# A change to a kernel

A Trainium2 kernel in raw Bass. Each change is traced through the code before it is run; then its result is given, and at the end why.

## The inputs

From the reference program:

~~~python
D_MODEL = 1024
BATCH = 1
SEQ = 1024
DEPTH = 1
CHUNK = 64
Q_BLOCK = 128
SPARSE_Q_BLOCK = 64
D_MIX = D_MODEL
A_HEADS = 4
A_QK_DIM = 64
A_V_DIM = 2 * A_QK_DIM
A_WIDTH = A_HEADS * A_V_DIM
A_QK_WIDTH = A_HEADS * 2 * A_QK_DIM
B_HEADS = 8
B_HEAD_DIM = 64
B_WIDTH = B_HEADS * B_HEAD_DIM
IDX_HEADS = 4
IDX_DIM = 64
TOPK_MAX = 256
N_BUCKETS = 32
MAX_DISTANCE = 128
N_BIAS_HEADS = A_HEADS + B_HEADS
EPS = 1e-6
SPLIT_SIZES = (A_QK_WIDTH, A_QK_WIDTH, A_WIDTH, A_WIDTH,
               B_WIDTH, B_WIDTH, B_WIDTH, B_WIDTH,
               IDX_HEADS * IDX_DIM, IDX_DIM, IDX_HEADS)
D_IN_PROJ = sum(SPLIT_SIZES)
kernel_name = "hybrid_diffattn_dsa_streaming_block"
_drawn_inputs = setup_inputs
def setup_inputs(seed: int = 0) -> dict:
    key = jax.random.key(seed)
    ks = jax.random.split(key, 12)
    f32 = jnp.float32
    x = jax.random.normal(ks[0], (BATCH, SEQ, D_MODEL), f32)
    norm_w = 1.0 + 0.01 * jax.random.normal(ks[1], (DEPTH, D_MODEL), f32)
    w_in = jax.random.normal(ks[2], (DEPTH, D_MODEL, D_IN_PROJ), f32) * D_MODEL ** -0.5
    w_out = jax.random.normal(ks[3], (DEPTH, D_MIX, D_MODEL), f32) * D_MIX ** -0.5
    lambda_q1 = 0.1 * jax.random.normal(ks[4], (DEPTH, A_QK_DIM), f32)
    lambda_k1 = 0.1 * jax.random.normal(ks[5], (DEPTH, A_QK_DIM), f32)
    lambda_q2 = 0.1 * jax.random.normal(ks[6], (DEPTH, A_QK_DIM), f32)
    lambda_k2 = 0.1 * jax.random.normal(ks[7], (DEPTH, A_QK_DIM), f32)
    subln_w = 1.0 + 0.01 * jax.random.normal(ks[8], (DEPTH, A_V_DIM), f32)
    rel_bias = 0.5 * jax.random.normal(ks[9], (N_BUCKETS, N_BIAS_HEADS), f32)
    final_norm_w = 1.0 + 0.01 * jax.random.normal(ks[10], (D_MODEL,), f32)
    return {"x": x, "norm_w": norm_w, "w_in": w_in, "w_out": w_out,
            "lambda_q1": lambda_q1, "lambda_k1": lambda_k1,
            "lambda_q2": lambda_q2, "lambda_k2": lambda_k2,
            "subln_w": subln_w, "rel_bias": rel_bias, "final_norm_w": final_norm_w}
def setup_inputs(seed=0):
    import zlib
    import numpy as np
    out = dict(_drawn_inputs(seed))
    spreads = {}
    factors = {'norm_w': 6.452,
     'lambda_k1': 5.597,
     'lambda_q2': 5.953,
     'subln_w': 8.0,
     'final_norm_w': 5.843}
    for name, (base, spread) in spreads.items():
        noise = np.random.default_rng([zlib.crc32(name.encode()), seed]).standard_normal(out[name].shape)
        drawn = base * np.exp(spread * noise) if base else spread * noise
        out[name] = __import__('jax').numpy.asarray(drawn.astype(out[name].dtype))
    for name, factor in factors.items():
        out[name] = (out[name] * factor).astype(out[name].dtype)
    return out
~~~

## The kernel

This version passes the check below. Parts that the changes do not touch are left out, as marked.

~~~python
import math
import concourse.bass as bass
import numpy as np
from concourse import mybir
SEQ, D_MODEL = 1024, 1024
P = 128
CHUNK = 64
TILES = SEQ // P
DB = D_MODEL // P
WIDTH = 512
HALF = 512
HEAD = 64
BLOCKS = WIDTH // P
# ... lines 14 to 50 left out
def build(nc, x, norm_w, w_in, w_out, lambda_q1, lambda_k1, lambda_q2, lambda_k2, subln_w,
# ... lines 52 to 55 left out
    def place(name, shape, dt, at=None):
        size = int(np.prod(shape[1:])) * (2 if dt == bf16 else 4)
        if at is None:
            at = top[0]
            top[0] += (size + 31) // 32 * 32
        return nc.alloc_sbuf_tensor_at(name, shape, dt, offset=at), at
    big_hi, big_hi_at = place("big_hi", [P, DB, SEQ], f32r)
    big_lo, big_lo_at = place("big_lo", [P, DB, SEQ], f32r)
    qT, qT_at = place("qT", [P, BLOCKS, SEQ], f32)
    kT, kT_at = place("kT", [P, BLOCKS, SEQ], f32)
# ... lines 66 to 73 left out
    score, _ = place("score", [P, max(total, TILES * WIDTH)], f32)
    mixB, _ = place("mixB", [P, BLOCKS, SEQ], f32, at=score_at)
# ... lines 76 to 80 left out
    w_lo, _ = place("w_lo", [P, SW, WIDTH], f32r)
    ident, _ = place("ident", [P, P], f32)
    subln, _ = place("subln", [P, P], f32)
    o_tmp, o_tmp_at = place("o_tmp", [P, 4, P], f32)
    sq_junk, _ = place("sq_junk", [P, P], bf16)
    nw, _ = place("nw", [P, DB], f32)
    probs_x, probs_x_at = place("probs_x", [P, 1, SEQ], f32)
    iw, _ = place("iw", [P, TILES * IDX_HEADS], f32)
    small, _ = place("small", [P, 128], f32)
    top8, _ = place("top8", [P, TILES - SEL0, 8], f32)
# ... lines 91 to 93 left out
    qT_r, _ = place("qT_r", [P, BLOCKS, SEQ], f32r, at=qT_at)
    kT_r, _ = place("kT_r", [P, BLOCKS, SEQ], f32r, at=kT_at)
# ... lines 96 to 103 left out
    q_part, _ = place("q_part", [HEAD, HALF], f32r, at=o_tmp_at)
    biasA_hi, biasA_hi_at = place("biasA_hi", [P, A_HEADS, BAND], f32r)
    near_low, _ = place("near_low", [P, 4, BAND], f32, at=biasA_hi_at)
    near_high, _ = place("near_high", [P, 3, BAND], f32)
    NEAR = 7
    biasA_lo, _ = place("biasA_lo", [P, A_HEADS, BAND], f32r, at=bias_at)
    ident_r, _ = place("ident_r", [P, P], f32r)
    k1_low = [place(f"k1_zero_low{b}", [P, SEQ], f32r)[0] for b in range(2)]
    wf_raw, _ = place("wf_raw", [P, 2, WIDTH], f32, at=probs_at + ROW)
    wf_hi, _ = place("wf_hi", [P, 2, WIDTH], f32r, at=probs_at + 3 * ROW)
# ... lines 114 to 120 stand in the diff
    widx_hi, _ = place("widx_hi", [P, DB, IDX_COLS], f32r, at=mixA_at)
    widx_lo, _ = place("widx_lo", [P, DB, IDX_COLS], f32r, at=bias_at)
    iqT, _ = place("iqT", [P, 2, SEQ], f32, at=v_at)
    ikT, _ = place("ikT", [P, SEQ], f32, at=v_at + 8192)
    iwT, _ = place("iwT", [IDX_HEADS, SEQ], f32, at=mask_at)
    relu, _ = place("relu", [P, RELUS, SEQ], f32, at=probs_at)
    table, _ = place("table", [BUCKETS, A_HEADS + B_HEADS], f32, at=probs_at)
    nw8, _ = place("nw8", [DB, P], f32, at=probs_at + 8192)
    sel, _ = place("sel", [BUCKETS, RELS], f32, at=probs_at + 64)
    band, _ = place("band", [A_HEADS + B_HEADS, RELS], f32, at=v_at + 12288)
    mx_hi, _ = place("mx_hi", [P, 2, DB, P], f32r, at=qT_at)
    mx_lo, _ = place("mx_lo", [P, 2, DB, P], f32r, at=qT_at + 8192)
    xres, _ = place("xres", [P, 2, D_MODEL], f32, at=kT_at)
    fw, _ = place("fw", [P, D_MODEL], f32, at=kT_at + 8192)
    y, _ = place("y", [P, 2, D_MODEL], f32, at=v_at)
    y_out, _ = place("y_out", [P, 2, D_MODEL], f32, at=v_at + 8192)
    y_junk, _ = place("y_junk", [P, D_MODEL], bf16, at=kT_at + 12288)
# ... lines 138 to 145 left out
    rsum = small[:, 28:36]
    rinv = small[:, 36:44]
# ... lines 148 to 157 left out
    ctx = ExitStack()
    with ctx:
        def sem(name):
# ... lines 161 to 166 stand in the diff
        def pair(n):
            return psum[:, n * 2 * HALF:(n + 1) * 2 * HALF]
        x_loaded = [sem(f"x_loaded{t}") for t in range(TILES)]
# ... lines 170 to 219 left out
        exp_done = sem("exp_done")
        combined = sem("combined")
        t_ready = sem("t_ready")
# ... lines 223 to 231 stand in the diff
        kh_copied = [sem(f"kh_copied{r}") for r in range(2)]
        split = sem("split")
        rootA = sem("rootA")
# ... lines 235 to 250 left out
        dve_own = sem("dve_own")
        pool_own = sem("pool_own")
        GROUPS = [(IDX_COL, IDX_COLS, "T")]
# ... lines 254 to 257 left out
        before = [0] + [6 + 8 * g for g in range(9)]
        moved = [0] + [n - 6 for n in before[1:]]
        A_GROUPS, B_GROUPS = range(1, 5), range(5, 9)
        CHUNKS = len(GROUPS) * DB
# ... lines 262 to 266 left out
        STEPS = BLOCKS * TILES
        def place_of(ph, s):
            return s // TILES, ORDER[ph][s % TILES]
        quads = {}
        n = 0
        for ph in range(2):
            for s in range(STEPS):
                nb = place_of(ph, s)[1] + 1
# ... lines 275 to 277 left out
                        quads[ph, s].append((n, m, j, min(4, nb - j)))
                        n += 1
        def probs_of(ph, s, m):
# ... lines 281 to 287 stand in the diff
            need = 1 if place_of(u // (2 * STEPS), u // 2 % STEPS)[1] < HALF // P else 2
            first = min(range(S_BANKS[u // (2 * STEPS)] - need + 1), key=lambda k: (max(last[k:k + need]), k))
            score_bank[u], bank_free[u] = first, max(last[first:first + need])
# ... lines 291 to 296 left out
        for q in range(n):
            mover[q] = 1 if q in short else 0
            moves[q] = sum(mover[k] == mover[q] for k in range(q + 1))
        def wait_moved(q):
            nc.tensor.wait_ge(t_moved[mover[q]], moves[q])
        def bank_user(n):
            return max(u for u in range(4 * STEPS)
                       if score_bank[u] <= n < score_bank[u] + (1 if place_of(1, u // 2 % STEPS)[1] < HALF // P else 2))
# ... lines 305 to 310 left out
        def h_bank(n):
            return bank(n if n < DB else 3 + n % DB % 3)
        def idx_cols(half, c):
            return slice(HALF // 2 if half == 0 and c < 2 else half * HALF, (half + 1) * HALF)
        def column_block(t):
            return divmod(t, 2)
        def wait_chunk_used(eng, n):
            g, d = divmod(n, DB)
            if d == DB - 1:
                eng.wait_ge(bank_ready, before[g + 1])
            elif g == Q_GROUP and d % 2 == 1:
# ... lines 322 to 330 left out
        def w_staged(n):
# ... lines 332 to 334 left out
            return w_raw[:, r, :] if n < CHUNKS or r == 0 else w_tail[:, r - 1, :]
# ... lines 336 to 339 left out
        def wait_loaded(eng, n):
            if n in FILLS:
                eng.wait_ge(wf_loaded[n % 2], 16 * ((n - Q0) // 2 + 1))
            else:
                eng.wait_ge(w_loaded[n % SW], 16 * sum(k % SW == n % SW and k not in FILLS for k in range(n + 1)))
# ... lines 345 to 348 left out
        near_units = [2 * s + m for s in range(STEPS) for m in range(2) if place_of(1, s)[1] >= SEL0]
        near_of = {u: k for k, u in enumerate(near_units)}
# ... lines 351 to 355 left out
        def last_step(t):
            return (BLOCKS - 1) * TILES + ORDER[1].index(t)
# ... lines 358 to 362 left out
            return 2 * t + len(pieces(t)) - 1
        def y_bank(t, p, width):
            return bank(4 + 2 * (t % 2) + p)[:, 0:width] if p < 2 else bank(0)[:, 0:width]
# ... lines 366 to 371 stand in the diff
        def _(sp):
            def load_x(t):
                sp.dma_start(xs[:, t, :], x[0, t * P:(t + 1) * P, :]).then_inc(x_loaded[t], 16)
            def load_chunk(n):
                if n in (Q0 + 2, Q0 + 3):
                    wait_split(sp, n - 1)
                elif n == Q0 + 5:
                    wait_split(sp, Q0 + 3)
                elif n >= SW and n not in FILLS:
                    wait_split(sp, same_slot(n))
                if n // DB == Q_GROUP:
                    c, h = divmod(n - Q0, 2)
                    c0 = GROUPS[Q_GROUP][0] + c * P
                    src = w_in[0, h * HALF:(h + 1) * HALF, c0:c0 + P].rearrange("(d p) c -> p d c", p=P)
                    into = wf_loaded[n % 2] if n in FILLS else w_loaded[n % SW]
                    sp.dma_start(w_staged(n).rearrange("p (d c) -> p d c", c=P), src).then_inc(into, 16)
                    return
                if n < CHUNKS:
                    c0, cols, _ = GROUPS[n // DB]
                    d = n % DB
                    src = w_in[0, d * P:(d + 1) * P, c0:c0 + cols]
                else:
                    d, half = divmod(n - CHUNKS, 2)
                    cols = WIDTH
                    src = w_out[0, d * P:(d + 1) * P, half * WIDTH:(half + 1) * WIDTH]
                sp.dma_start(w_staged(n)[:, 0:cols], src).then_inc(w_loaded[n % SW], 16)
            for t in range(TILES):
                load_x(t)
                if t == TILES // 2 - 1:
                    for n in range(SW):
                        load_chunk(n)
            for n in range(SW, DB):
                load_chunk(n)
            sp.dma_start(table[:, :], rel_bias).then_inc(table_loaded, 16)
            sp.dma_start(sel[:, :], selector).then_inc(table_loaded, 16)
            sp.dma_start(subln[:, :], subln_w.to_broadcast([P, P])).then_inc(consts_loaded, 16)
            for k, row in enumerate((lambda_q1, lambda_k1, lambda_q2, lambda_k2)):
                sp.dma_start(lam4[:, k, :], row.to_broadcast([P, HEAD])).then_inc(consts_loaded, 16)
            for n in range(DB, DB + SW):
                load_chunk(n)
            nh = A_HEADS + B_HEADS
            sp.wait_ge(band_out, 1)
            sp.dma_start(bass.AP(compact, 0, [[RELS, nh], [1, RELS]]), band[:, :]).then_inc(band_stored, 16)
            sp.wait_ge(band_stored, 16)
            sp.dma_start(bass.AP(scratch, 0, [[nh * RELS, P], [1, nh * RELS]]),
                         bass.AP(compact, 0, [[0, P], [1, nh * RELS]])).then_inc(band_stored, 16)
            sp.wait_ge(band_stored, 32)
            def load_bias(h):
                sp.dma_start(bias[:, h, :],
                             bass.AP(scratch, h * RELS + P - 1, [[nh * RELS - 1, P], [1, BAND]])
                             ).then_inc(bias_loaded, 16)
            def copy_keys(ph, b):
                _, k0, k1 = stacks[ph][b % 2]
                sp.wait_ge(kh_made, ph * BLOCKS + b + 1)
                sp.dma_start(k0[HEAD:P, :].bitcast(f32), k0[0:HEAD, :].bitcast(f32)).then_inc(kh_copied[b % 2], 16)
                sp.dma_start(k1[0:HEAD, :].bitcast(f32), k1[HEAD:P, :].bitcast(f32)).then_inc(kh_copied[b % 2], 16)
            sp.wait_ge(bank_ready, before[1])
            for h in range(A_HEADS):
                load_bias(h)
            for n in range(DB + SW, Q0 - 2):
                load_chunk(n)
            load_chunk(Q0)
            load_chunk(Q0 + 1)
            load_chunk(Q0 - 2)
            load_chunk(Q0 - 1)
            copy_keys(0, 0)
            copy_keys(0, 1)
            load_chunk(Q0 + 2)
            copy_keys(0, 2)
            load_chunk(Q0 + 3)
            copy_keys(0, 3)
            sp.wait_ge(s_ready, units_before(0, BLOCKS - 1))
            for n in range(Q0 + 4, Q0 + 4 + SW):
                load_chunk(n)
            for h in range(A_HEADS, nh):
                load_bias(h)
            for n in range(Q0 + 4 + SW, CHUNKS):
                load_chunk(n)
            copy_keys(1, 0)
            load_chunk(CHUNKS)
# ... lines 452 to 462 stand in the diff
                         ).then_inc(fw_loaded, 16)
            for t in range(TILES + 1):
                if t < TILES:
                    if t >= 2:
                        sp.wait_ge(y_summed, 2 * t - 2)
                    sp.dma_start(xres[:, t % 2, :], x[0, t * P:(t + 1) * P, :]
                                 ).then_inc(xres_loaded[t % 2], 16)
                if t >= 1:
                    sp.wait_ge(y_scaled[1], t)
                    sp.dma_start(out[0, (t - 1) * P:t * P, CUT:D_MODEL], y_out[:, (t - 1) % 2, CUT:D_MODEL]
                                 ).then_inc(stored[(t - 1) % 2], 16)
            sp.wait_ge(stored[0], 16 * TILES)
            sp.wait_ge(stored[1], 16 * TILES)
        @block.gpsimd
        def _(pool):
# ... lines 478 to 482 left out
            link(pool.memset(ident[:, :], 0.0))
            pool.affine_select(out=ident[:, :], in_=ident[:, :], compare_op=ALU.not_equal, fill=1.0,
                               base=0, pattern=[[-1, P]], channel_multiplier=1).then_inc(consts_made, 1)
            for tile in k1_low:
                pool.memset(tile[0:HEAD, :].bitcast(f32), 0.0)
            pool.wait_ge(x_rstd, 3)
            pool.tensor_scalar(xs[:, 2, :], xs[:, 2, :], rstd[:, 2:3], 0.0, ALU.mult, ALU.add
# ... lines 490 to 496 left out
            def rounded(out, src):
                return pool.tensor_scalar(out, src, 1.0, 0.0, ALU.mult, ALU.add)
            def rest(out, src, high):
                return pool.tensor_tensor(out, src, high.bitcast(f32), ALU.subtract)
            def split_q(ph, b, half):
                c = slice(half * HALF, (half + 1) * HALF)
                q1, k0, _ = stacks[ph][b % 2]
                part = q_part[:, :] if b == 0 else k0[0:HEAD, c]
                link(rounded(q1[HEAD:P, c], qT[HEAD:P, b, c]))
                link(rest(q1[0:HEAD, c], qT[HEAD:P, b, c], q1[HEAD:P, c]))
                link(rounded(part, qT[0:HEAD, b, c]))
                link(rest(qT_r[HEAD:P, b, c], qT[0:HEAD, b, c], part))
                ins = rounded(qT_r[0:HEAD, b, c], qT[0:HEAD, b, c])
                if half == 1:
                    ins.then_inc(split, 1)
                    pool.wait_ge(split, ph * BLOCKS + b + 1)
                else:
                    link(ins)
            def split_k(ph, b, half):
                c = slice(half * HALF, (half + 1) * HALF)
                _, k0, k1 = stacks[ph][b % 2]
                link(rounded(k0[0:HEAD, c], kT[0:HEAD, b, c]))
                link(rounded(k1[HEAD:P, c], kT[HEAD:P, b, c]))
                link(rest(k1_low[b % 2][HEAD:P, c], kT[HEAD:P, b, c], k1[HEAD:P, c]))
                link(rest(kT_r[0:HEAD, b, c], kT[0:HEAD, b, c], k0[0:HEAD, c]))
                ins = pool.memset(kT_r[HEAD:P, b, c].bitcast(f32), 0.0)
                if half == 1:
                    ins.then_inc(kh_made, 1)
                    pool.wait_ge(kh_made, ph * BLOCKS + b + 1)
# ... lines 526 to 564 left out
            for s in range(STEPS):
# ... lines 566 to 569 left out
                pool.wait_ge(o_moved, s + 1)
                pool.tensor_tensor(g, g, o_tmp[:, s % 4, :], ALU.mult).then_inc(o_gated, 1)
# ... lines 572 to 580 left out
                elif s == 14:
                    low(Q0 + 3)
                elif s == STEPS - 4:
                    low(Q0 + 4)
            pool.wait_ge(consts_loaded, 16 * 5)
            link(pool.tensor_scalar(subln[:, :], subln[:, :], 1.0 - LAMBDA_INIT, 0.0, ALU.mult, ALU.add))
            for n in range(Q0 + 5, B_GROUPS[-1] * DB):
                low(n)
                if n // DB in B_GROUPS[1:3] and n % 4 == 2:
# ... lines 590 to 594 left out
                    for s in steps:
                        b, i = place_of(0, s)
                        g = mixA[:, i, b * P:(b + 1) * P]
                        ins = pool.tensor_scalar(g, g, rA[:, s:s + 1], 0.0, ALU.mult, ALU.add)
                    link(ins)
                    for s in steps:
                        b, i = place_of(0, s)
                        g = mixA[:, i, b * P:(b + 1) * P]
                        pool.tensor_tensor(g, g, subln[:, :], ALU.mult).then_inc(mixA_done, 1)
            project_low(1)
            def w_out_parts(n):
                d, half = divmod(n - CHUNKS, 2)
                dst = slice(half * WIDTH, (half + 1) * WIDTH)
                wait_loaded(pool, n)
                pool.tensor_scalar(big_hi[:, d, dst], w_staged(n), 1.0, 0.0, ALU.mult, ALU.add
                                   ).then_inc(wout_hi, 1)
                pool.wait_ge(wout_hi, n - CHUNKS + 1)
                pool.tensor_tensor(big_lo[:, d, dst], w_staged(n),
                                   big_hi[:, d, dst].bitcast(f32), ALU.subtract).then_inc(w_lo_made, 1)
            def near(k):
                s, m = divmod(near_units[k], 2)
                b, i = place_of(1, s)
# ... lines 617 to 630 left out
            for s in range(STEPS):
                b, piece = divmod(s, TILES)
                near_through(NEAR + sum(u < 2 * s for u in near_units))
                if b < 3 and piece < 4:
                    pool.wait_ge(near_made, ahead[0])
                    split_part(1, b + 1, piece)
                elif (b, piece) in OUT_TIMES:
                    n = CHUNKS + OUT_TIMES.index((b, piece))
                    w_out_parts(n)
                    wait_split(pool, n)
            pool.wait_ge(s_ready, 4 * STEPS)
# ... lines 642 to 648 stand in the diff
                pool.tensor_tensor(lo, src, hi.bitcast(f32), ALU.subtract).then_inc(mixBT_split, 1)
            mixB_parts(0)
            for n in range(LATE, CHUNKS + 2 * DB):
# ... lines 652 to 655 left out
        def _(act):
# ... lines 657 to 666 left out
            def high_h(n):
                half, d = divmod(n, DB)
# ... lines 669 to 688 left out
            act.activation(nw[:, :], bank(7)[:, 0:DB], ACT.Copy).then_inc(nw_moved, 1)
# ... lines 690 to 711 left out
            def move(g):
                kind = GROUPS[g][2]
# ... lines 714 to 770 left out
            def move_ik(twin):
                act.wait_ge(bank_ready, 1)
                act.activation(ikT[twin * HEAD:(twin + 1) * HEAD, 0:HALF],
                               bank(IDX_BANKS[0][0])[0:HEAD, :], ACT.Copy).then_inc(idx_moved, 1)
# ... lines 775 to 801 left out
            def exp(ph, s, m):
# ... lines 803 to 813 left out
                act.activation(probs_of(ph, s, m)[:, 0:length], score_of(u, 0, length), ACT.Exp,
                               bias=negmax[:, u % 4:u % 4 + 1], scale=-1.0,
                               accum_out=rsum[:, u % 8:u % 8 + 1]).then_inc(exp_done, 1)
# ... lines 817 to 824 left out
            def finish(s):
                if s >= 1:
                    act.wait_ge(o_squared, s)
                act.wait_ge(o_moved, s + 1)
# ... lines 829 to 832 left out
            for s in range(STEPS + 2):
                qs = quads[0, s - 1] if 1 <= s <= STEPS else []
# ... lines 835 to 864 left out
            for s in range(STEPS + 1):
                qs = quads[1, s - 1] if s >= 1 else []
# ... lines 867 to 901 left out
        def _(pe):
# ... lines 903 to 917 left out
            pe.transpose(bank(7)[:, 0:DB], nw8[:, :], ident[0:DB, 0:DB]).then_inc(nw_turned, 1)
# ... lines 919 to 1039 left out
            def project(g):
                c0, cols, kind = GROUPS[g]
                for d in range(DB):
# ... lines 1043 to 1045 left out
                    for t in range(8):
                        if d == 0 and g == A_GROUPS[0]:
                            pe.wait_ge(idx_relu, (TILES - SEL0) * IDX_HEADS - 3 + t // 2)
                        elif d == 0 and g == B_GROUPS[1]:
                            if t < FILL_BANK:
                                pe.wait_ge(bank_moved, moved[g - 1] + 4 + t + 1)
                            elif t == O_BANK:
                                pe.wait_ge(o_moved, STEPS)
# ... lines 1054 to 1106 left out
            def scores(ph, s, m):
# ... lines 1108 to 1113 left out
                if bank_free[u] >= 0:
                    pe.wait_ge(exp_done, bank_free[u] + 1)
                if s % TILES == 0 and m == 0:
                    pe.wait_ge(kh_made, ph * BLOCKS + b + 1)
                    pe.wait_ge(kh_copied[b % 2], 32 * (ph * BLOCKS // 2 + b // 2 + 1))
                    pe.wait_ge(split, ph * BLOCKS + b + 1)
# ... lines 1120 to 1137 left out
            def turn(ph, s, quad):
                q, m, j, nj = quad
                if ph == 0:
                    pe.wait_ge(combined, s + 1)
                else:
                    pe.wait_ge(exp_done, (STEPS + s) * 2 + m + 1)
                if q >= 2:
                    wait_moved(q - 2)
                p = probs_of(ph, s, m)
                for k in range(nj):
                    ins = pe.transpose(bank(T_BANK + q % 2)[:, k * P:(k + 1) * P],
                                       p[:, (j + k) * P:(j + k + 1) * P], ident[:, :])
                ins.then_inc(t_ready, 1)
            def weigh(s, quad):
                q, m, j, nj = quad
                b, i = place_of(0, s)
                if j == 0 and s >= 1:
                    pe.wait_ge(o_moved, s)
                wait_moved(q)
                for k in range(nj):
                    ins = pe.matmul(bank(O_BANK)[:, 0:P], probsT[0][:, q % 4, k * P:(k + 1) * P],
                                    v[:, j + k, b * P:(b + 1) * P], start=(j + k == 0), stop=(j + k == i))
                ins.then_inc(pv_done, 1)
            def weigh_heads(s, first, second):
                b, i = place_of(1, s)
                j, nj = first[2:]
                if j == 0:
                    pe.wait_ge(o_moved, STEPS + s)
                wait_moved(first[0])
                wait_moved(second[0])
                for k in range(nj):
                    for q, m, _, _ in (first, second):
                        cols = slice(b * P + m * HEAD, b * P + (m + 1) * HEAD)
                        ins = pe.matmul(bank(O_BANK)[m * HEAD:(m + 1) * HEAD, 0:P], v[:, j + k, cols],
                                        probsT[1][:, q % 4, k * P:(k + 1) * P],
# ... lines 1173 to 1183 stand in the diff
                else:
                    pe.wait_ge(mixT_lo, t - 1)
                for c in range(4):
                    ins = pe.transpose(bank(2 * t % 4)[:, c * P:(c + 1) * P], mixA[:, t, c * P:(c + 1) * P],
                                       ident[:, :])
                ins.then_inc(mixT_ready, 1)
            def attend_all():
                scores(0, 0, 0)
                scores(0, 0, 1)
                for s in range(STEPS + 1):
                    t = s - 1
                    qs = quads[0, t] if t >= 0 else []
# ... lines 1196 to 1199 left out
                    if s == STEPS:
                        pe.wait_ge(exp_done, 2 * STEPS)
                        rest_of_query(Q0 + 4, 0)
                    for quad in qs[0:2]:
                        turn(0, t, quad)
# ... lines 1205 to 1210 left out
                    for quad in qs:
                        weigh(t, quad)
            FIRST_TURNS = 10
            def attend_chosen():
                scores(1, 0, 0)
                scores(1, 0, 1)
# ... lines 1217 to 1224 stand in the diff
                    if s == 0:
# ... lines 1226 to 1241 stand in the diff
                    elif s == STEPS:
                        turn_mix(1)
                    for k in range(0, len(qs), 2):
                        weigh_heads(t, qs[k], qs[k + 1])
# ... lines 1246 to 1250 left out
            for t in range(TILES):
                if 2 <= t + 1 < TILES:
                    turn_mix(t + 1)
# ... lines 1254 to 1260 stand in the diff
                        pe.wait_ge(y_summed, 2 * (t - 2) + half + 1)
                    cols = slice(c0, c1)
                    o = y_bank(t, half, c1 - c0)
                    for e in range(DB):
                        if t == 0:
                            wait_split(pe, CHUNKS + 2 * e + half)
                        if e == BLOCKS and half == 0:
                            pe.wait_ge(mixBT_split, t + 1)
                        for k, (a, w) in enumerate(((mx_hi, big_hi), (mx_hi, big_lo), (mx_lo, big_hi))):
# ... lines 1270 to 1273 left out
        def _(dve):
            own = [0]
            def link(ins):
                own[0] += 1
                ins.then_inc(dve_own, 1)
                dve.wait_ge(dve_own, own[0])
            def inverse_root(root, var, done, a):
                link(dve.reciprocal(root, root))
                link(dve.scalar_tensor_tensor(out=a, in0=root, scalar=-0.5, in1=root, op0=ALU.mult, op1=ALU.mult))
                link(dve.tensor_tensor(a, a, var, ALU.mult))
                ins = dve.scalar_tensor_tensor(out=root, in0=a, scalar=1.5, in1=root, op0=ALU.add, op1=ALU.mult)
# ... lines 1285 to 1289 left out
            def low_h(n):
                half, d = divmod(n, DB)
                cols = slice(half * HALF, (half + 1) * HALF)
                dve.wait_ge(hT_hi, n + 1)
                dve.scalar_tensor_tensor(out=big_lo[:, d, cols], in0=h_bank(n), scalar=nw[:, d:d + 1],
                                         in1=big_hi[:, d, cols].bitcast(f32), op0=ALU.mult,
# ... lines 1296 to 1298 left out
            def refine(root, half_var, done):
                link(dve.reciprocal(root, root))
                link(dve.scalar_tensor_tensor(out=t_a[:, 0:1], in0=root, scalar=half_var, in1=root, op0=ALU.mult,
                                              op1=ALU.mult))
                dve.scalar_tensor_tensor(out=root, in0=t_a[:, 0:1], scalar=1.5, in1=root, op0=ALU.add, op1=ALU.mult
                                         ).then_inc(done, 1)
            def norm_one(t):
                dve.wait_ge(x_squared, t + 1)
                dve.tensor_scalar(varx[:, t:t + 1], ssx[:, t:t + 1], -0.5 / D_MODEL, -0.5 * EPS, ALU.mult, ALU.add
# ... lines 1308 to 1312 left out
            def variance(t):
                dve.wait_ge(x_squared, t + 2)
                dve.tensor_scalar(varx[:, t:t + 2], ssx[:, t:t + 2], 1.0 / D_MODEL, EPS, ALU.mult, ALU.add
# ... lines 1316 to 1321 left out
            def scale_x(t, cols=slice(0, D_MODEL)):
                dve.tensor_scalar(xs[:, t, cols], xs[:, t, cols], rstd[:, t:t + 1], None, ALU.mult
# ... lines 1324 to 1346 left out
            def move_iwT(half):
# ... lines 1348 to 1350 left out
                dve.tensor_scalar(iwT[:, cols], o, IDX_SCALE, None, ALU.mult).then_inc(iwT_moved, 1)
# ... lines 1352 to 1398 left out
            dve.tensor_copy(band[:, :], bank(2)[0:nh, P:P + RELS]).then_inc(band_out, 1)
# ... lines 1400 to 1406 left out
            for twin in range(2):
                dve.tensor_copy(ikT[twin * HEAD:(twin + 1) * HEAD, HALF:SEQ],
                                bank(IDX_BANKS[1][0])[0:HEAD, :]).then_inc(ik_moved, 1)
            for n in range(6, EARLY):
                add_idx(n)
            move_iw(range(TILES // 2, TILES), bank(5), 2)
# ... lines 1413 to 1415 left out
            for m in range(2):
                link(dve.tensor_tensor(lam4[:, 2 * m, :], lam4[:, 2 * m, :], lam4[:, 2 * m + 1, :], ALU.mult))
# ... lines 1418 to 1426 left out
            def later(ins):
                own[0] += 1
                ins.then_inc(dve_own, 1)
                return own[0]
            far_done, inverted, factor_done = {}, {}, {}
            def far_min(ph, s, m):
                i = place_of(ph, s)[1]
# ... lines 1434 to 1439 left out
                elif far:
                    least = farmin[:, u % 4:u % 4 + 1]
                    o = score_of(u, 0, far)
                    far_done[u] = later(dve.tensor_tensor_reduce(
                        out=o, in0=o, in1=mask[:, score_off[i]:score_off[i] + far], scale=1.0,
                        scalar=UNSEEN_MIN, op0=ALU.add, op1=ALU.min, accum_out=least))
            def soften(ph, s, m):
                b, i = place_of(ph, s)
# ... lines 1448 to 1452 left out
                if u in far_done:
                    dve.wait_ge(dve_own, far_done[u])
                    least = farmin[:, u % 4:u % 4 + 1]
                o = score_of(u, length - w, length)
                if u >= 4:
                    dve.wait_ge(exp_done, u - 3)
# ... lines 1459 to 1463 left out
                dve.tensor_tensor_reduce(out=o, in0=o, in1=added, scale=1.0,
                                         scalar=least, op0=ALU.add, op1=ALU.min,
                                         accum_out=negmax[:, u % 4:u % 4 + 1]).then_inc(max_ready, 1)
# ... lines 1467 to 1473 stand in the diff
                        dve.wait_ge(t_ready, q + 1)
                        if q >= 4:
                            dve.wait_ge(pv_done, q - 3)
                        dve.tensor_copy(probsT[ph][:, q % 4, 0:nj * P], bank(T_BANK + q % 2)[:, 0:nj * P]
                                        ).then_inc(t_moved[1], 1)
            def factor(s):
                c = 2 * s % 8
                dve.wait_ge(dve_own, inverted[0, s])
                factor_done[s] = later(dve.scalar_tensor_tensor(
                    out=comb_c[:, s % 2:s % 2 + 1], in0=rsum[:, c:c + 1], scalar=neglam,
                    in1=rinv[:, c + 1:c + 2], op0=ALU.mult, op1=ALU.mult))
            def combine(s):
                dve.wait_ge(dve_own, factor_done[s])
                length = P * (place_of(0, s)[1] + 1)
                p1, p2 = (probs_of(0, s, m)[:, 0:length] for m in range(2))
                dve.scalar_tensor_tensor(out=p1, in0=p2, scalar=comb_c[:, s % 2:s % 2 + 1], in1=p1,
                                         op0=ALU.mult, op1=ALU.add).then_inc(combined, 1)
            def finishA(s):
# ... lines 1492 to 1495 left out
                dve.tensor_scalar(o_tmp[:, s % 4, :], bank(O_BANK)[:, 0:P],
                                  rinv[:, 2 * s % 8:2 * s % 8 + 1], None, ALU.mult).then_inc(o_moved, 1)
# ... lines 1498 to 1505 left out
            for s in range(STEPS):
# ... lines 1507 to 1510 left out
                invert(0, s)
# ... lines 1512 to 1519 left out
            link(dve.tensor_scalar(ssA, ssA, 1.0 / P, EPS, ALU.mult, ALU.add))
# ... lines 1521 to 1528 left out
            select(1, SEL0 + 1, TILES - 2, done=range(SEL0 + 1, TILES - 2))
            select(1, TILES - 1)
# ... lines 1531 to 1554 stand in the diff
                                  bank(2 * t % 4)[:, :].rearrange("p (c q) -> p c q", q=P),
                                  mx_hi[:, t % 2, 0:BLOCKS, :].bitcast(f32), ALU.subtract
                                  ).then_inc(mixT_lo, 1)
# ... lines 1558 to 1560 left out
            soften(1, 0, 0)
            far_min(1, 0, 1)
            soften(1, 0, 1)
# ... lines 1564 to 1583 stand in the diff
                if t >= 1:
                    k = t - 1
                    dve.wait_ge(xres_loaded[k % 2], 16 * (k // 2 + 1))
# ... lines 1587 to 1591 left out
                    for p, (c0, c1) in enumerate(pieces(k)):
# ... lines 1593 to 1601 left out
                        dve.tensor_tensor(y_out[:, k % 2, c0:c1], y[:, k % 2, c0:c1], fw[:, c0:c1], ALU.mult
                                          ).then_inc(y_weighed, 1)
                        dve.wait_ge(y_squared, q + 1)
                        if p == 0:
                            link(dve.tensor_scalar(halfvar0, ssA[:, q:q + 1], -0.5 / D_MODEL, -0.5 * EPS, ALU.mult,
                                                   ALU.add))
                            dve.tensor_scalar(t_a[:, 1:2], ssA[:, q:q + 1], 1.0 / D_MODEL, EPS, ALU.mult, ALU.add
                                              ).then_inc(y_var, 1)
                        elif q < n:
                            link(dve.scalar_tensor_tensor(out=halfvar0, in0=ssA[:, q:q + 1], scalar=-0.5 / D_MODEL,
                                                          in1=halfvar0, op0=ALU.mult, op1=ALU.add))
                            dve.wait_ge(y_var, q - k)
                            dve.scalar_tensor_tensor(out=t_a[:, 1:2], in0=ssA[:, q:q + 1], scalar=1.0 / D_MODEL,
                                                     in1=t_a[:, 1:2], op0=ALU.mult, op1=ALU.add
                                                     ).then_inc(y_var, 1)
                    link(dve.scalar_tensor_tensor(out=halfvar, in0=ssA[:, n:n + 1], scalar=-0.5 / D_MODEL,
                                                  in1=halfvar0, op0=ALU.mult, op1=ALU.add))
# ... lines 1619 to 1623 left out
                    dve.tensor_scalar(rest_of_row, rest_of_row, rstd[:, k:k + 1], None, ALU.mult
# ... lines 1625 to 1627 left out
def kernel(**inputs):
# ... lines 1629 to 1636 left out
    for name, a in arrays.items():
        args.append(nc.dram_tensor(name, a.shape, f32, kind="ExternalInput").ap())
    args.append(nc.dram_tensor("out_y", (1, SEQ, D_MODEL), f32, kind="ExternalOutput").ap())
# ... lines 1640 to 1642 left out
~~~

## The check

Each version is built for the chip and then run in the instruction-level simulator with its race detector on. The run must end, and the outputs must be finite and agree with the reference within bounds. A version can fail by a data race, a semaphore race, a deadlock, NaN or inf, wrong values, a read of memory that it has not written, or a refusal by the build. The simulator fills memory that was never written with NaN and refuses most reads of bytes that still belong to an earlier tile. The race detector takes semaphore waits and drains, with what follows from them, as order. Queue order serves between TensorE's matmuls and transposes, except in the row-tile case below; on another engine it does not order a compute instruction's write after an earlier compute instruction's read, whatever the distance. It also counts as data races, when nothing orders them, two engines on one PSUM bank and 32-partition quadrant, reads included; two matmuls from different row tiles of one tiling mode into one bank and quadrant; and two Pool instructions in which different Q7 cores both read or both write the same 16 partitions, the cores being counted from each operand's start partition. A wait on an engine's compute instruction covers its earlier compute instructions. Most reads of SBUF or PSUM bytes last written under another tensor's name are refused, padding included.

## Change 1, to the kernel above

~~~diff
--- before.py
+++ after.py
@@ -114,7 +114,7 @@
     wf_lo, _ = place("wf_lo", [P, 2, WIDTH], f32r, at=probs_x_at)
     assert top[0] <= nc.sbuf_usable_end, (top[0], nc.sbuf_usable_end)
     w_tail, _ = place("w_tail", [P, 2, WIDTH], f32, at=w_hi_at + 2 * ROW)
-    shares, _ = place("shares", [P, 2, HEAD], f32, at=o_tmp_at)
+    shares, _ = place("shares", [P, 4, P], f32, at=o_tmp_at)
     lam4, _ = place("lam4", [P, 4, HEAD], f32, at=mask_at + 4096)
     xs, _ = place("xs", [P, TILES, D_MODEL], f32, at=qT_at)
     x_junk, _ = place("x_junk", [P, D_MODEL], bf16, at=probs_at + 12 * 1024)
@@ -161,6 +161,7 @@
             return ctx.enter_context(nc.semaphore(name))
         psum = ctx.enter_context(nc.psum_tensor("psum", [P, 8 * HALF], f32))
         scratch = nc.dram_tensor("bias_scratch", [P * (A_HEADS + B_HEADS) * RELS], f32, kind="Internal")
+        sum_rows = nc.dram_tensor("sum_rows", [4 * 2 * P], f32, kind="Internal")
         compact = nc.dram_tensor("bias_row", [(A_HEADS + B_HEADS) * RELS], f32, kind="Internal")
         def bank(n):
             return psum[:, n * HALF:(n + 1) * HALF]
@@ -223,9 +224,10 @@
         t_moved = [sem("t_moved_act"), sem("t_moved_dve")]
         pv_done = sem("pv_done")
         o_moved = sem("o_moved")
-        shares_made = sem("shares_made")
-        shares_turned = sem("shares_turned")
-        gate_scaled = sem("gate_scaled")
+        sums_inverted = sem("sums_inverted")
+        shares_stored = sem("shares_stored")
+        shares_loaded = sem("shares_loaded")
+        mixB_scaled = sem("mixB_scaled")
         o_squared = sem("o_squared")
         o_gated = sem("o_gated")
         kh_made = sem("kh_made")
@@ -281,7 +283,7 @@
             if ph == 1:
                 return probs[:, (2 * s + m) % 4, :]
             return probs[:, s % 2 if m == 0 else 2, :]
-        S_BANKS, BACK_BANK, O_BANK, T_BANK = (4, 4), 4, 5, 6
+        S_BANKS, O_BANK, T_BANK = (4, 5), 5, 6
         score_bank, bank_free = {}, {}
         last = [-1] * S_BANKS[1]
         for u in range(4 * STEPS):
@@ -366,6 +368,7 @@
         REST_AHEAD = 2
         OUT_TIMES = [(0, 4), (1, 4), (1, 6), (2, 4), (2, 6)] + [(3, piece) for piece in range(7)]
         LATE = CHUNKS + len(OUT_TIMES)
+        SHARE_LAG = 4
         WARM_TURNS, BETWEEN = 36, (4, 5)
         block = ctx.enter_context(nc.Block())
         @block.sync
@@ -452,11 +455,34 @@
             wait_chunk_used(sp, CHUNKS - 1)
             load_chunk(CHUNKS + 1)
             load_chunk(CHUNKS + 2)
-            for b in range(1, BLOCKS):
-                copy_keys(1, b)
-                for n in range(CHUNKS + 3 + (0, 1, 3)[b - 1], CHUNKS + 3 + (1, 3, 6)[b - 1]):
-                    load_chunk(n)
-            for n in range(CHUNKS + 9, CHUNKS + 2 * DB):
+            def store_sums(s):
+                c = 2 * s % 8
+                sp.wait_ge(sums_inverted, s + 1)
+                if s >= 4:
+                    sp.wait_ge(shares_loaded, 32 * (s - 3))
+                sp.dma_start(bass.AP(sum_rows, s % 4 * 2 * P, [[1, P], [P, 2]]), rinv[:, c:c + 2]
+                             ).then_inc(shares_stored, 16)
+            def load_shares(s):
+                sp.wait_ge(shares_stored, 16 * (s + 1))
+                if s >= 4:
+                    sp.wait_ge(mixB_scaled, s - 3)
+                for m in range(2):
+                    sp.dma_start(shares[m * HEAD:(m + 1) * HEAD, s % 4, :],
+                                 bass.AP(sum_rows, (s % 4 * 2 + m) * P, [[0, HEAD], [1, P]])
+                                 ).then_inc(shares_loaded, 16)
+            for s in range(STEPS):
+                b, piece = divmod(s, TILES)
+                store_sums(s)
+                if s >= 1:
+                    load_shares(s - 1)
+                if piece == 5 and b + 1 < BLOCKS:
+                    copy_keys(1, b + 1)
+                for k, (after, split_at) in enumerate(OUT_TIMES):
+                    if s == after * TILES + split_at + 2:
+                        load_chunk(CHUNKS + 3 + k)
+            load_shares(STEPS - 1)
+            for n in range(CHUNKS + 3 + sum(b * TILES + piece + 2 < STEPS for b, piece in OUT_TIMES),
+                           CHUNKS + 2 * DB):
                 load_chunk(n)
             sp.wait_ge(s_ready, 4 * STEPS)
             sp.dma_start(fw[:, :], final_norm_w.rearrange("(o n) -> o n", o=1).to_broadcast([P, D_MODEL])
@@ -642,7 +668,7 @@
             def mixB_parts(t):
                 hi, lo = mx_hi[:, t % 2, BLOCKS:DB, :], mx_lo[:, t % 2, BLOCKS:DB, :]
                 src = mixB[:, :, t * P:(t + 1) * P]
-                pool.wait_ge(o_moved, STEPS + last_step(t) + 1)
+                pool.wait_ge(mixB_scaled, last_step(t) + 1)
                 if t >= 2:
                     pool.wait_ge(y_ready, 2 * t - 2)
                 link(pool.tensor_scalar(hi, src, 1.0, 0.0, ALU.mult, ALU.add))
@@ -1173,11 +1199,6 @@
                                         start=(j + k == 0), stop=(j + k == i))
                         if k == nj - 1:
                             ins.then_inc(pv_done, 1)
-            def turn_shares(s):
-                pe.wait_ge(shares_made, s + 1)
-                pe.wait_ge(gate_scaled, s)
-                pe.transpose(bank(BACK_BANK)[:, 0:P], shares.rearrange("p m d -> p (m d)"), ident[:, :]
-                             ).then_inc(shares_turned, 1)
             def turn_mix(t):
                 if t < 2:
                     pe.wait_ge(exp_done, bank_user(2 * t % 4) + 1)
@@ -1217,8 +1238,7 @@
                 for s in range(STEPS + 1):
                     t = s - 1
                     qs = quads[1, t] if t >= 0 else []
-                    long = len(qs) == 4
-                    for quad in qs[0:1 if long else 2]:
+                    for quad in qs[0:2]:
                         turn(1, t, quad)
                     if s + 1 < STEPS:
                         scores(1, s + 1, 0)
@@ -1226,16 +1246,10 @@
                         pe.wait_ge(bank_moved, moved[B_GROUPS[-1] + 1])
                         for _ in range(FIRST_TURNS):
                             pe.transpose(bank(T_BANK + 1)[:, 0:P], ident[:, :], ident[:, :])
-                    if long:
-                        turn(1, t, qs[1])
-                    elif qs:
-                        turn_shares(t)
                     if s + 1 < STEPS:
                         scores(1, s + 1, 1)
-                    if long:
-                        turn(1, t, qs[2])
-                        turn_shares(t)
-                        turn(1, t, qs[3])
+                    for quad in qs[2:4]:
+                        turn(1, t, quad)
                     if s == STEPS - 1:
                         pe.wait_ge(mixA_done, STEPS)
                         turn_mix(0)
@@ -1254,7 +1268,7 @@
                 pe.wait_ge(mixT_lo, t + 1)
                 for half, (c0, c1) in enumerate(pieces(t)):
                     if t == 0 and half == 0:
-                        pe.wait_ge(gate_scaled, STEPS)
+                        pe.wait_ge(exp_done, bank_user(4) + 1)
                     elif t == 0:
                         pe.wait_ge(o_moved, 2 * STEPS)
                     if t >= 2 and half < 2:
@@ -1467,7 +1481,12 @@
             def invert(ph, s):
                 c = 2 * s % 8
                 dve.wait_ge(exp_done, 2 * (ph * STEPS + s) + 2)
-                inverted[ph, s] = later(dve.reciprocal(rinv[:, c:c + 2], rsum[:, c:c + 2]))
+                if ph == 0:
+                    inverted[ph, s] = later(dve.reciprocal(rinv[:, c:c + 2], rsum[:, c:c + 2]))
+                    return
+                if s >= 4:
+                    dve.wait_ge(shares_stored, 16 * (s - 3))
+                dve.reciprocal(rinv[:, c:c + 2], rsum[:, c:c + 2]).then_inc(sums_inverted, 1)
             def turned(ph, quads):
                 for q, m, j, nj in quads:
                     if mover[q] == 1:
@@ -1531,24 +1550,17 @@
             last_score = score[:, score_off[TILES - 1]:score_off[TILES - 1] + SEQ]
             dve.tensor_scalar(mask[:, score_off[TILES - 1]:score_off[TILES - 1] + SEQ], last_score, TAKEN, MASKED,
                               ALU.not_equal, ALU.mult).then_inc(last_mask_made, 1)
-            def share(s):
-                c = 2 * s % 8
-                dve.wait_ge(dve_own, inverted[1, s])
-                if s >= 1:
-                    dve.wait_ge(shares_turned, s)
-                dve.tensor_copy(shares[:, :, :], rinv[:, c:c + 2].unsqueeze(2).broadcast_to([P, 2, HEAD])
-                                ).then_inc(shares_made, 1)
-            def scale_gate(s):
-                b, i = place_of(1, s)
-                g = mixB[:, b, i * P:(i + 1) * P]
-                dve.wait_ge(shares_turned, s + 1)
-                dve.tensor_tensor(g, bank(BACK_BANK)[:, 0:P], g, ALU.mult).then_inc(gate_scaled, 1)
             def finishB(s):
                 b, i = place_of(1, s)
                 g = mixB[:, b, i * P:(i + 1) * P]
-                dve.wait_ge(gate_scaled, s + 1)
                 dve.wait_ge(pv_done, quads_through(1, s))
                 dve.tensor_tensor(g, bank(O_BANK)[:, 0:P], g, ALU.mult).then_inc(o_moved, 1)
+            def scale_mix(s):
+                b, i = place_of(1, s)
+                g = mixB[:, b, i * P:(i + 1) * P]
+                dve.wait_ge(o_moved, STEPS + s + 1)
+                dve.wait_ge(shares_loaded, 32 * (s + 1))
+                dve.tensor_tensor(g, g, shares[:, s % 4, :], ALU.mult).then_inc(mixB_scaled, 1)
             def mix_low(t):
                 dve.wait_ge(mixT_hi, t + 1)
                 dve.tensor_tensor(mx_lo[:, t % 2, 0:BLOCKS, :],
@@ -1564,20 +1576,26 @@
             dve.wait_ge(bank_moved, moved[9])
             for s in range(STEPS + 2):
                 qs = quads[1, s - 1] if 1 <= s <= STEPS else []
-                if 1 <= s <= STEPS:
-                    invert(1, s - 1)
-                    share(s - 1)
+                few = len(qs) == 2
+                if s >= SHARE_LAG and not few:
+                    scale_mix(s - SHARE_LAG)
                 if s >= 2:
                     finishB(s - 2)
                 turned(1, qs)
+                if qs and not few:
+                    invert(1, s - 1)
                 if s + 1 < STEPS:
                     for m in range(2):
                         far_min(1, s + 1, m)
                         soften(1, s + 1, m)
-                if 1 <= s <= STEPS:
-                    scale_gate(s - 1)
+                if few:
+                    invert(1, s - 1)
+                    if s >= SHARE_LAG:
+                        scale_mix(s - SHARE_LAG)
                 if STEPS - 1 <= s <= STEPS:
                     mix_low(s - STEPS + 1)
+            for s in range(STEPS + 2 - SHARE_LAG, STEPS):
+                scale_mix(s)
             for t in range(TILES + 1):
                 if 2 <= t < TILES:
                     mix_low(t)
~~~

### Trace

1. The diff in order.
   - `shares` grows from `[P, 2, HEAD]` to `[P, 4, P]` at `o_tmp_at`.
   - The DRAM tensor `sum_rows`, 1024 floats, is new.
   - Semaphores `shares_made`, `shares_turned` and `gate_scaled` go. `sums_inverted`, `shares_stored`, `shares_loaded` and `mixB_scaled` come.
   - `S_BANKS` becomes (4, 5) and `BACK_BANK` goes, so bank 4 takes phase 1 scores.
   - `SHARE_LAG = 4` is new.
   - SP gains `store_sums` and `load_shares`. Key copies and w_out loads move into its 32-trip loop.
   - `mixB_parts` waits on `mixB_scaled`.
   - PE loses `turn_shares`, its turns are regrouped, and the y wait changes to `exp_done`.
   - `invert` for phase 1 increments `sums_inverted`.
   - `share` and `scale_gate` are replaced by `scale_mix` after `finishB`, and the DVE loop is rearranged.

2. Space and names. `shares` takes 4*128*4 = 2048 bytes per partition, exactly the size of `o_tmp` `[P, 4, P]`, so it stays inside that region. `q_part` on the same bytes is 512*4 = 2048.
   Could a phase 0 `o_tmp` read or a phase 1 `q_part` access still be pending when `load_shares(0)` writes? The chain is `shares_stored`, then `sums_inverted` 1, then `exp_done` 2*32+2 = 66. Those exps need phase 1 scores, and PE waits `split` at 5 for them. The pool increment behind `split` comes after the block 0 parts and the phase 0 gating. That chain closes it.
   The two DMAs write partitions 0-63 and 64-127 of slot s%4, all 128 columns, under the name `shares`. `scale_mix` reads exactly these.

3. DRAM indexing. `store_sums(s)` writes address s%4*256 + p + 128*m from `rinv[p, c+m]`. `load_shares` reads row s%4*2+m, 128 contiguous floats, repeated over 64 partitions with step 0. Partition m*64+d, column q thus receives 1/sum of head m at query q. The phase 1 output in bank 5 has partitions m*64.. for head m and columns for queries, so the factor matches. The largest address is 3*256+255 = 1023, inside 1024. The two-element inner step of 128 gives one descriptor per element, 256 in all, far below 65,535 per engine. The source repeat is allowed by the Trainium skill's DMA rules.

4. DVE order and counts. SHARE_LAG is 4. Trips s=4..33 call `scale_mix(s-4)`, covering 0..29, by the first branch or the `few` branch. At s=33 `qs` is empty, `few` is false, and 29 is scaled. The tail `range(30, 32)` covers 30 and 31.
   `invert(1, s-1)` runs once on each of trips 1..32, in either branch. `finishB(s-2)` covers 0..31. At s=4 `scale_mix(0)` needs `o_moved` 33, which `finishB(0)` gave on trip 2. `mixB_scaled` follows step order, so `last_step(t)+1` fits `mixB_parts`.

5. Could SP and DVE block each other? `scale_mix(k)` on trip k+4 needs load k, which SP issues after `store_sums(k+1)`. That needs `invert(1, k+1)` on trip k+2, earlier on DVE. `load_shares(k)` waits `mixB_scaled` k-3, met by `scale_mix(k-4)` on trip k. `invert(1, s)` with s=4 waits for `shares_stored` 16, from store 0. On SP, `copy_keys(1, 1)` stands at s=5, while pool makes those keys on pieces 2 and 3. W_out loads stand two steps after the matching pool split. The last one, (3, 6), would fall at s=32 and is left to the tail: 11 in the loop, so the tail starts at CHUNKS+14. No cycle appears in the printed lines.

6. Bank 4. Every phase 1 score unit is recorded in `score_bank` and `bank_free` over five banks, and PE waits `exp_done` before reuse. The first y use of bank 4 waits `exp_done` for `bank_user(4)`. `turn_mix` waits on the users of banks 0 and 2. The removed transposes were the other users of bank 4, so the change of owner closes.

7. The reuse of `rinv` and `sum_rows`. For s=4, DVE overwrites the columns of step 0 after `shares_stored` reaches 16, and SP overwrites row group 0 after `shares_loaded` reaches 32. These give the intended distances only if 16 means store 0 finished and 32 means both loads of step 0 finished. The next step takes that up.

8. What can meet `shares_stored` >= 16? SP's first trips:
   - s=0: wait `sums_inverted` 1, issue store 0 (+16).
   - s=1: wait `sums_inverted` 2, issue store 1 (+16 on the same semaphore). Then `load_shares(0)` waits `shares_stored` 16.
   
   Is store 1 ordered after completion of store 0? `store_sums(1)` has no wait on `shares_stored`, since its only extra wait starts at s=4 and is on `shares_loaded`. DVE's `invert(1, 1)` waits only `exp_done`, also without a `shares_stored` wait. So both stores can be in flight when SP stands at the wait for 16.
   The Trainium skill's DMA page says a stream's completion is not FIFO per issuing engine, and that with two DMAs in flight on one semaphore the later one's engine completions can fill the earlier one's count. The value 16 can come from increments of store 1 while store 0's bytes are still landing. Load 0 would then read `sum_rows` rows 0 and 1 unordered with their write.

9. Does a later wait repair it? Middle trip s=10: store 10 waits `shares_loaded` 32*7, that is load 6, and `load_shares(9)` waits 160. Load 6 gives at most that stores up to about 7 are done; stores 9 and 10 are again in flight together, so the wait for 160 is ambiguous. Last trip s=31: store 31 precedes the wait for 16*31 in the same way. Only `load_shares(31)`, waiting for all 512, is unambiguous.

10. The same question for `shares_loaded`. Load 0 (two DMAs, 32) is issued on SP's trip 1 and load 1 (another 32) on trip 2, with no wait on `shares_loaded` between. `scale_mix(0)` on DVE waits 32, and increments of load 1 can supply part of it. Four trips of lag make it unlikely in time but add no ordering edge. The neighbouring streams show the contrast: `xres_loaded[t % 2]`, `stored[(t - 1) % 2]` and `kh_copied[b % 2]` use a semaphore per slot.

11. Weighing. Banks, sizes, values, step counts and progress all hold in the printed lines. The new streams put several outstanding DMAs on one counter and wait for partial totals, on every schedule. The first wait affected is SP's `shares_stored` 16 in `load_shares(0)`. The unordered DRAM and SBUF accesses are consequences of it, so a data race is the second candidate. The forecast is that the check stops on a semaphore race at `shares_stored`.

Verdict before the run: it fails with a semaphore race (chance of passing: 7 in 100).

### Result

The version was refused by the build.

~~~text
ValueError: Your last dimension for sum_rows ap.ap=[[1, 128], [128, 2]] isn't contiguous! This results in O(n) DMAs for 1 element each. Fix or silence with `dma_start(..., allow_slow_non_contiguous=True)` or `with nc.allow_non_contiguous_dma(reason=...)`, which add [1, 1] padding
  line 1658, in kernel: build(nc, *args)
  line 374, in build: @block.sync
  line 475, in _: store_sums(s)
  line 463, in store_sums: sp.dma_start(bass.AP(sum_rows, s % 4 * 2 * P, [[1, P], [P, 2]]), rinv[:, c:c + 2]
~~~

## Trying a fix

The build refuses the destination that `store_sums(0)` builds: `[[1, P], [P, 2]]` is the message's `[[1, 128], [128, 2]]`, whose last dimension takes two elements 128 apart. The change set this off by storing both columns of `rinv` in one DMA. Step 3 counted the descriptors, but not this refusal. `load_shares` needs each head's 128 floats contiguous, so interleaving the heads would only move the stride into the load. A repair must store one column per DMA, which fills a contiguous row of `sum_rows`. No other printed new DMA has a strided last dimension. Steps 8 and 10 name a further fault behind the refusal: unfinished steps share one counter. With 32 per step, a semaphore per slot s%4 separates them for both streams.

~~~diff
--- before.py
+++ after.py
@@ -226,6 +226,6 @@
         o_moved = sem("o_moved")
         sums_inverted = sem("sums_inverted")
-        shares_stored = sem("shares_stored")
-        shares_loaded = sem("shares_loaded")
+        shares_stored = [sem(f"shares_stored{r}") for r in range(4)]
+        shares_loaded = [sem(f"shares_loaded{r}") for r in range(4)]
         mixB_scaled = sem("mixB_scaled")
         o_squared = sem("o_squared")
@@ -460,9 +460,10 @@
                 sp.wait_ge(sums_inverted, s + 1)
                 if s >= 4:
-                    sp.wait_ge(shares_loaded, 32 * (s - 3))
-                sp.dma_start(bass.AP(sum_rows, s % 4 * 2 * P, [[1, P], [P, 2]]), rinv[:, c:c + 2]
-                             ).then_inc(shares_stored, 16)
+                    sp.wait_ge(shares_loaded[s % 4], 32 * (s // 4))
+                for m in range(2):
+                    sp.dma_start(bass.AP(sum_rows, (s % 4 * 2 + m) * P, [[1, P], [1, 1]]),
+                                 rinv[:, c + m:c + m + 1]).then_inc(shares_stored[s % 4], 16)
             def load_shares(s):
-                sp.wait_ge(shares_stored, 16 * (s + 1))
+                sp.wait_ge(shares_stored[s % 4], 32 * (s // 4 + 1))
                 if s >= 4:
                     sp.wait_ge(mixB_scaled, s - 3)
@@ -470,5 +471,5 @@
                     sp.dma_start(shares[m * HEAD:(m + 1) * HEAD, s % 4, :],
                                  bass.AP(sum_rows, (s % 4 * 2 + m) * P, [[0, HEAD], [1, P]])
-                                 ).then_inc(shares_loaded, 16)
+                                 ).then_inc(shares_loaded[s % 4], 16)
             for s in range(STEPS):
                 b, piece = divmod(s, TILES)
@@ -1486,5 +1487,5 @@
                     return
                 if s >= 4:
-                    dve.wait_ge(shares_stored, 16 * (s - 3))
+                    dve.wait_ge(shares_stored[s % 4], 32 * (s // 4))
                 dve.reciprocal(rinv[:, c:c + 2], rsum[:, c:c + 2]).then_inc(sums_inverted, 1)
             def turned(ph, quads):
@@ -1560,5 +1561,5 @@
                 g = mixB[:, b, i * P:(i + 1) * P]
                 dve.wait_ge(o_moved, STEPS + s + 1)
-                dve.wait_ge(shares_loaded, 32 * (s + 1))
+                dve.wait_ge(shares_loaded[s % 4], 32 * (s // 4 + 1))
                 dve.tensor_tensor(g, g, shares[:, s % 4, :], ALU.mult).then_inc(mixB_scaled, 1)
             def mix_low(t):
~~~

Each store now fills 128 consecutive floats, with a last dimension of one element. Both DMAs of a step give 32 on its slot. Store s follows the wait for load s-4, and load s follows `scale_mix(s - 4)`, so each slot's next increments come after the waits on its previous ones. Six more semaphores are needed. The main remaining risk is bank 4's first phase 1 score, whose wait may stand in left-out lines; passing is somewhat more likely than not. Chance of passing: 62 in 100.

The patched version passed the check.

The pass confirms that one-column stores are accepted and that no second failure follows; it was not run on a chip. The patch removes the refusal but not what the message objects to: its last pair `[1, 1]` is the padding that the message says the opt-outs add, and the store still moves one 4-byte element at a time, 256 per step, now in two DMAs. For the store it only quiets the build. The cause's "must store one column per DMA" is too strong: the message itself offers an opt-out. The semaphore split had no run alone, so the need for it is not proven. The forecast's risk at bank 4 guessed at left-out lines.

## Why change 1 failed

The rule is the builder's own, given in its message: without an opt-out, a DMA's last dimension has to be contiguous. The Trainium skill's DMA page says why this matters: a strided last dimension lowers to one descriptor per element. Before the change these values met no such rule, since VectorE copied them into `shares` and a TensorE transpose turned them, with no DMA.

On a chip. The build refuses this version, so no program exists and nothing reaches a chip.

The trace in hindsight. Step 3 stopped short at a count that is true: "The two-element inner step of 128 gives one descriptor per element, 256 in all, far below 65,535 per engine." It found the offending pattern but tested it only against a descriptor limit, and assumed that the builder takes any legal pattern. The last pair `[P, 2]` with no opt-out on the call was reason to ask whether the build lets it through.

Steps 8 to 10 describe a separate hazard: store 1's increments are ordered neither after the wait for 16 nor after store 0's increments. No run shows it, because the build stopped first. In the patched version slot s%4 has its own pair of semaphores, and a slot's next DMAs are issued after the waits on its previous ones. Step 11 ranked that hazard first, although a build refusal comes before any simulation. Step 6 says too much in "The removed transposes were the other users of bank 4": `h_bank(4)` is bank 4 as well, and what orders the first phase 1 score there after earlier work is not in the printed lines.

To carry over. When a change to a raw Bass kernel adds a DMA, read the last [step, count] pair of its access patterns before any ordering question: with a step above 1 and a count above 1, the build refuses it unless an explicit opt-out is given. Splitting the DMA into contiguous rows avoids the refusal, but here, with one column of `rinv` as the source (one element per partition), the store still moves one element at a time.
